# A change to a kernel

A Trainium2 kernel in raw Bass. Each change is traced through the code before it is run; then its result is given, and at the end why.

## The inputs

From the reference program:

~~~python
D_MODEL = 1024
BATCH = 1
SEQ = 512
DEPTH = 1
CONV_WIDTH = 512
CONV_KERNEL = 31
N_HEADS = 8
HEAD_K = 64
HEAD_V = 64
KEY_DIM = N_HEADS * HEAD_K
VAL_DIM = N_HEADS * HEAD_V
SHORT_CONV = 4
CHUNK = 64
N_GROUPS = 4
EXPERTS_PER_GROUP = 8
N_EXPERTS = N_GROUPS * EXPERTS_PER_GROUP
TOP_K = 2
D_EXPERT = 256
EPS = 1e-6
IN_SPLITS = (2 * CONV_WIDTH, KEY_DIM, KEY_DIM, VAL_DIM, VAL_DIM, N_HEADS, N_HEADS, D_MODEL, D_MODEL)
D_IN = 2 * CONV_WIDTH + 2 * KEY_DIM + 2 * VAL_DIM + 2 * N_HEADS + 2 * D_MODEL
kernel_name = 'hybrid_conformer_gdn_hiermoe'
_drawn_inputs = setup_inputs
def setup_inputs(seed: int = 0) -> dict:
    key = jax.random.key(seed)
    ks = jax.random.split(key, 24)
    L = DEPTH
    def nrm(k, shape, scale):
        return jax.random.normal(k, shape, dtype=jnp.float32) * scale
    def gain(k, shape):
        return 1.0 + 0.01 * jax.random.normal(k, shape, dtype=jnp.float32)
    dt = jnp.exp(jax.random.uniform(ks[12], (L, N_HEADS), minval=np.log(1e-3), maxval=np.log(1e-1)))
    return {
        'x': nrm(ks[0], (BATCH, SEQ, D_MODEL), 1.0),
        'norm_mix_gain': gain(ks[1], (L, D_MODEL)),
        'w_in': nrm(ks[2], (L, D_MODEL, D_IN), D_MODEL ** -0.5),
        'conv_dw_w': nrm(ks[3], (L, CONV_KERNEL, CONV_WIDTH), CONV_KERNEL ** -0.5),
        'conv_dw_b': nrm(ks[4], (L, CONV_WIDTH), 0.01),
        'conv_ln_gain': gain(ks[5], (L, CONV_WIDTH)),
        'conv_ln_bias': nrm(ks[6], (L, CONV_WIDTH), 0.01),
        'w_conv_out': nrm(ks[7], (L, CONV_WIDTH, D_MODEL), CONV_WIDTH ** -0.5),
        'gdn_conv_w': nrm(ks[8], (L, SHORT_CONV, 2 * KEY_DIM + VAL_DIM), SHORT_CONV ** -0.5),
        'gdn_a_log': jnp.log(jax.random.uniform(ks[9], (L, N_HEADS), minval=1.0, maxval=16.0)),
        'gdn_dt_bias': jnp.log(jnp.expm1(dt)),
        'gdn_norm_gain': gain(ks[10], (L, HEAD_V)),
        'w_gdn_out': nrm(ks[11], (L, VAL_DIM, D_MODEL), VAL_DIM ** -0.5),
        'w_out': nrm(ks[13], (L, D_MODEL, D_MODEL), D_MODEL ** -0.5),
        'norm_ffn_gain': gain(ks[14], (L, D_MODEL)),
        'w_router_group': nrm(ks[15], (L, D_MODEL, N_GROUPS), D_MODEL ** -0.5),
        'b_router_group': nrm(ks[16], (L, N_GROUPS), 0.01),
        'w_router_expert': nrm(ks[17], (L, D_MODEL, N_EXPERTS), D_MODEL ** -0.5),
        'b_router_expert': nrm(ks[18], (L, N_EXPERTS), 0.01),
        'w_expert_gate': nrm(ks[19], (L, N_EXPERTS, D_MODEL, D_EXPERT), D_MODEL ** -0.5),
        'w_expert_up': nrm(ks[20], (L, N_EXPERTS, D_MODEL, D_EXPERT), D_MODEL ** -0.5),
        'w_expert_down': nrm(ks[21], (L, N_EXPERTS, D_EXPERT, D_MODEL), D_EXPERT ** -0.5),
        'final_norm_gain': gain(ks[22], (D_MODEL,)),
    }
def setup_inputs(seed=0):
    import zlib
    import numpy as np
    out = dict(_drawn_inputs(seed))
    spreads = {}
    factors = {'norm_mix_gain': 3.958,
     'conv_dw_b': 3.702,
     'conv_ln_gain': 5.928,
     'conv_ln_bias': 6.505,
     'gdn_norm_gain': 3.866,
     'norm_ffn_gain': 3.301,
     'b_router_group': 5.264,
     'b_router_expert': 3.43,
     'final_norm_gain': 5.655}
    for name, (base, spread) in spreads.items():
        noise = np.random.default_rng([zlib.crc32(name.encode()), seed]).standard_normal(out[name].shape)
        drawn = base * np.exp(spread * noise) if base else spread * noise
        out[name] = __import__('jax').numpy.asarray(drawn.astype(out[name].dtype))
    for name, factor in factors.items():
        out[name] = (out[name] * factor).astype(out[name].dtype)
    return out
~~~

## The kernel

This version passes the check below. Parts that the changes do not touch are left out, as marked.

~~~python
from contextlib import ExitStack
# ... lines 2 to 7 stand in the diff
AX = mybir.AxisListType
P = 128
EPS = 1e-6
NEG = -1e30
class Signals:
    def __init__(self, nc, ctx):
        self.nc, self.ctx, self.sems, self.count = nc, ctx, {}, {}
    def __getitem__(self, name):
        if name not in self.sems:
            self.sems[name] = self.ctx.enter_context(self.nc.semaphore(name))
        return self.sems[name]
    def tell(self, ins, name, by=1):
# ... lines 20 to 26 stand in the diff
    CW = a["w_conv_out"].shape[1]
    TAPS = a["conv_dw_w"].shape[1]
    CF = CW // P
    H = a["gdn_a_log"].shape[1]
    VD = a["w_gdn_out"].shape[1]
    DK = VD // H
    NP = H // 2
    ST = a["gdn_conv_w"].shape[1]
    NG = a["w_router_group"].shape[2]
    NE = a["w_router_expert"].shape[2]
    EG = NE // NG
    DE = a["w_expert_gate"].shape[3]
    JE = DE // P
    HALF = 512
    NH2 = D // HALF
    WSLOT = KT * HALF
    ESLOT = 3 * KT * DE
    UN = 4
    LV = 7
    GRP = 4
    NR = NG + NE
    C_CONV, C_Q = 0, 2 * CW
    C_K, C_V, C_ZG = C_Q + VD, C_Q + 2 * VD, C_Q + 3 * VD
    C_AB = C_Q + 4 * VD
    C_GC, C_GD = C_AB + 2 * H, C_AB + 2 * H + D
    with ExitStack() as ctx:
        S = Signals(nc, ctx)
        tell = S.tell
        def wait(eng, name, n):
            if not isinstance(n, int) or n > 0:
# ... lines 57 to 63 stand in the diff
            top[0] += n
            assert top[0] <= ARENA, top[0]
            return top[0] - n
        def at(off, *shape):
            n = 1
            for s in shape:
                n *= s
            v = arena[:, off:off + n]
            if len(shape) == 1:
                return v
            names = "abcd"[:len(shape)]
            return v.rearrange(f"p ({' '.join(names)}) -> p {' '.join(names)}", **dict(zip(names[1:], shape[1:])))
        R_HT = take(KT * T)
        R_RING = take(3 * WSLOT)
        R_SIG = take(2 * KT * T)
        R_EXP = take(0)
        R_QK = take(2 * NP * T)
        R_VTOK = take(NT * VD)
        R_KDEC = take(NT * VD)
        R_QKT = take(H * T)
        R_U = take(H * T)
        R_ZG = take(NT * VD)
        assert top[0] - R_EXP >= 3 * ESLOT
# ... lines 87 to 104 stand in the diff
        vtok = at(R_VTOK, NT, VD)
        kdec = at(R_KDEC, NT, VD)
# ... lines 107 to 123 left out
        ident = at(take(P), P)
# ... lines 125 to 132 left out
        g1 = at(take(KT), KT)
        wab = at(take(KT * 2 * H), KT, 2 * H)
        absb = at(take(NT * 2 * H), NT, 2 * H)
        alog = at(take(H), H)
        dtb = at(take(H), H)
        gng = at(take(DK), DK)
# ... lines 139 to 141 left out
        beta, gt, y_sp, sp_a, sp_b, gcum, glast, eg, egl, kds, nk, nq, rk, rq, brk, brk2 = (tok() for _ in range(16))
# ... lines 143 to 146 left out
        ssq = tok()
        oss = at(take(NT * H), NT, H)
# ... lines 149 to 155 stand in the diff
        ysb = [at(R_RING + ESLOT + i * D, D) for i in range(2)]
        R_S2 = R_RING + 2 * WSLOT
# ... lines 158 to 184 left out
        zero = at(R_ZG, D)
        gath = [at(R_EXP + i * D, D) for i in range(2 * NT)]
        bank = [ctx.enter_context(nc.psum_tensor(f"bank{i}", [P, 512], F32))[:, :] for i in range(8)]
        def bc(ap, shape):
            return ap.to_broadcast(shape)
        def heads(v):
            return v.rearrange("p (h d) -> p h d", h=H)
        def per_head(s, c):
            return bc(s[:, c, :].unsqueeze(2), [P, H, DK])
# ... lines 194 to 200 stand in the diff
                  ("wgo", a["w_gdn_out"][0].rearrange("(f p) n -> p f n", p=P)),
# ... lines 202 to 207 stand in the diff
            used = [None] * 8
            nxt = [0]
            held = []
            def begin(name, freed_by, b=None):
                if b is None:
                    if nxt[0] % 8 in held:
                        nxt[0] += 1
                    b = nxt[0] % 8
                    nxt[0] += 1
                if used[b] is not None:
                    wait(pe, *used[b])
                used[b] = freed_by
                jobs[name] = [b, None, None]
                return bank[b]
            def end(ins, name, fam):
                n = tell(ins, fam)
# ... lines 224 to 230 stand in the diff
                    ins = pe.transpose(b[:, c * P:(c + 1) * P], xs[:, c, :].rearrange("p (q k) -> p k q", k=KT)[:, k, :],
                                       ident)
# ... lines 233 to 236 left out
            for i in range(CF):
                pe.transpose(b[:, i * NS:(i + 1) * NS], dwstage[0:NS, i * P:(i + 1) * P], ident[0:NS, 0:NS])
            for f in range(3 * NP):
# ... lines 240 to 264 stand in the diff
                    ins = pe.transpose(b[:, c * P:(c + 1) * P], src[:, p, c * P:(c + 1) * P], ident)
# ... lines 266 to 271 stand in the diff
            pe.matmul(b[:, 0:SC], triu, gt.rearrange("p a b -> p (a b)"), start=True, stop=True)
            ins = pe.matmul(b[:, SC:2 * SC], ones, gt.rearrange("p a b -> p (a b)"), start=True, stop=True)
# ... lines 274 to 280 left out
                proj("v", f, ("qkv", 2 * NP + f), ("pad_ready", 2 * NP + f + 1), "qkv_mm")
            for p in range(NP):
# ... lines 283 to 302 stand in the diff
                wait(pe, "gb_ready", h + 1)
# ... lines 304 to 316 left out
            for grp in range(H // GRP):
# ... lines 318 to 326 left out
                for lv in range(1, LV):
# ... lines 328 to 340 left out
                    for h in hh:
# ... lines 342 to 344 left out
                        last = lv == LV - 1
# ... lines 346 to 360 left out
                    for h in hh:
# ... lines 362 to 365 left out
                        for c in range(NT):
                            ins = pe.transpose(b[:, c * P:(c + 1) * P], Tm[:, q, c, :], ident)
# ... lines 368 to 376 stand in the diff
                if c > 0:
                    b = begin(("KS", c), ("st_ready", 2 * c - 1))
                    wait(pe, "S_ready", 2 * c)
# ... lines 380 to 386 stand in the diff
                wait(pe, "r_ready", c)
# ... lines 388 to 407 left out
                wait(pe, "qk_ready", NT * H)
                for h in range(H):
                    ins = pe.matmul(b[:, h * DK:(h + 1) * DK], qkT[:, h, c, :], vn[:, h * DK:(h + 1) * DK], start=True,
# ... lines 411 to 418 stand in the diff
                    ins = pe.transpose(b[:, p * P:(p + 1) * P], o_s[:, p * P:(p + 1) * P], ident)
                end(ins, ("oT", c), "oT_tr")
            b = begin("mean", ("xc_ready", CF))
            wait(pe, "dw_done", CF)
# ... lines 423 to 456 stand in the diff
                    wait(pe, "h2_ready", c + 1)
# ... lines 458 to 472 left out
            for c in range(NT):
# ... lines 474 to 485 stand in the diff
                    h2_tile(c - 1)
# ... lines 487 to 576 left out
        def ready(eng, name):
            b, fam, n = jobs[name]
            wait(eng, fam, n)
            return bank[b]
        @block.sync
        def _(sp):
# ... lines 583 to 585 left out
            sp.dma_start(g1, a["norm_mix_gain"][0].rearrange("(p k) -> p k", k=KT)).then_inc(S["ld_small"], 16)
            sp.dma_start(dwstage[0:TAPS, :], a["conv_dw_w"][0]).then_inc(S["ld_stage"], 16)
            for i, n in enumerate(("conv_dw_b", "conv_ln_gain", "conv_ln_bias")):
                sp.dma_start(dwstage[TAPS + i:TAPS + i + 1, :], a[n]).then_inc(S["ld_stage"], 16)
            sp.dma_start(gcstage[0:ST, :], a["gdn_conv_w"][0]).then_inc(S["ld_stage"], 16)
# ... lines 591 to 606 stand in the diff
            wgd = a["w_expert_gate"][0].rearrange("(g j) (p k) n -> g j p k n", j=UN, k=KT)
# ... lines 608 to 610 left out
            def expert(g, j):
# ... lines 612 to 631 stand in the diff
                sp.dma_start(hs[j][0:CAP, :], shv[0, j]).then_inc(S[f"ld_h{j}"], 16)
            with sp.Fori(1, NE // UN) as g:
                for j in range(UN):
                    e = g * UN + j
                    sp.wait_ge(S["ex_tr"], 2 * (e - UN) + 2)
                    sp.dma_start(hs[j][0:CAP, :], shv[g, j]).then_inc(S[f"ld_h{j}"], 16)
# ... lines 638 to 654 left out
        def _(gp):
            n_chain = [0]
            def link(ins):
                n_chain[0] += 1
                ins.then_inc(S["pool_chain"], 1)
                gp.wait_ge(S["pool_chain"], n_chain[0])
# ... lines 661 to 679 left out
            gp.wait_ge(S["consts"], 5)
# ... lines 681 to 685 left out
            gp.memset(Sst, 0.0).then_inc(S["consts"], 1)
# ... lines 687 to 698 stand in the diff
                    wait(gp, "G_mm", h - 1)
                gp.tensor_copy(gb[h % 2], bc(gt[:, :, h:h + 1], [P, NT, P])).then_inc(S["gb_ready"], 1)
            wait(gp, "ktok_copied", NP)
            wait(gp, "kds_ready", 1)
# ... lines 703 to 708 stand in the diff
            gbc(1)
            gp.wait_ge(S["ld_small"], 64)
            for c in range(NT):
# ... lines 712 to 717 stand in the diff
                for q in range(GRP):
# ... lines 719 to 722 left out
                    if grp > 0:
                        wait(gp, "X_mm", grp * (LV - 1) * GRP)
                    link(masked(h, 0, q, U[:, h, :, :]))
                    gp.tensor_tensor(U[:, h, :, :], bc(ident.unsqueeze(1), [P, NT, P]), U[:, h, :, :],
                                     ALU.subtract).then_inc(S["U0_ready"], 1)
                for lv in range(1, LV):
                    for q in range(GRP):
# ... lines 730 to 735 stand in the diff
            gp.dma_start(rbias[:, 0:NG], a["b_router_group"][0].partition_broadcast(P)).then_inc(S["ld_rbias"], 16)
            gp.dma_start(rbias[:, NG:NR], a["b_router_expert"][0].partition_broadcast(P)).then_inc(S["ld_rbias"], 16)
            gp.iota(desc, [[0, NT], [-1, NE]], NE, 0, allow_small_or_imprecise_dtypes=True).then_inc(S["rconst"], 1)
            gp.iota(descg, [[0, NT], [-1, NG]], NG, 0, allow_small_or_imprecise_dtypes=True).then_inc(S["rconst"], 1)
            gp.iota(iota_c, [[0, NT], [CAP, NE]], 0, 0, allow_small_or_imprecise_dtypes=True).then_inc(S["rconst"], 1)
            gp.wait_ge(S["idx_ready"], 1)
            gp.wait_ge(S["zeroed"], 16 * (NE * CAP // P))
# ... lines 743 to 758 left out
            for c in range(NT):
                for r in range(2):
                    gp.indirect_dma_start(out=gath[2 * c + r], out_offset=None, in_=sorted_y,
                                          in_offset=bass.IndirectOffsetOnAxis(ap=slot_idx[:, c, r, 1:2], axis=0),
                                          bounds_check=NE * CAP - 1, oob_is_err=False).then_inc(S[f"ld_y{c}"], 16)
        @block.scalar
        def _(act):
# ... lines 766 to 771 left out
            act.wait_ge(S["ss"], NT)
# ... lines 773 to 794 stand in the diff
                tell(act.activation(dst, cacc[f % 3], ACT.Silu), "silu_ready")
            def squares(name, n):
                src = ready(act, name)
                if n >= 2:
                    act.wait_ge(S["ss_done"], n - 1)
# ... lines 800 to 809 stand in the diff
            act.activation(kds, kds, ACT.Exp).then_inc(S["exps"], 1)
            act.activation(egl, glast, ACT.Exp).then_inc(S["exps"], 1)
# ... lines 812 to 827 left out
            act.activation(nq, ssq, ACT.Sqrt, scale=float(DK), bias=epsb64).then_inc(S["norms"], 1)
            for i in range(CF):
                src = ready(act, ("cb", i))
# ... lines 831 to 837 stand in the diff
                hh = range(grp * GRP, (grp + 1) * GRP)
                for h in hh:
                    act.wait_ge(S["diff_ready"], NT * (h + 1))
                    act.activation(dec[h % 2], dec[h % 2], ACT.Exp).then_inc(S["dec_ready"], 1)
# ... lines 842 to 854 left out
            act.wait_ge(S["U_ready"], H)
            act.wait_ge(S["D_mm"], H * (LV - 1))
            gates = [(g, m) for g in range(2) for m in range(KT)]
            def gate(upto):
# ... lines 859 to 874 stand in the diff
                act.activation(ors[:, c, :], oss[:, c, :], ACT.Sqrt, scale=1.0 / DK, bias=epsb).then_inc(S["ors"], 1)
# ... lines 876 to 893 stand in the diff
            def h2T_copy(c):
# ... lines 895 to 898 left out
            for c in range(NT):
# ... lines 900 to 904 left out
                act.activation(sm["ss2"][:, c:c + 1], sm["ss2"][:, c:c + 1], ACT.Sqrt, scale=1.0 / D,
                               bias=epsb).then_inc(S["rms2"], 1)
# ... lines 907 to 950 left out
            for c in range(NT):
# ... lines 952 to 956 left out
                act.activation(sm["r3"][:, c:c + 1], sm["ss3"][:, c:c + 1], ACT.Sqrt, scale=1.0 / D,
                               bias=epsb).then_inc(S["rms3"], 1)
        @block.vector
        def _(v):
            n_chain = [0]
            def link(ins):
                n_chain[0] += 1
                ins.then_inc(S["dve_chain"], 1)
                v.wait_ge(S["dve_chain"], n_chain[0])
            TT, TS, STT = v.tensor_tensor, v.tensor_scalar, v.scalar_tensor_tensor
# ... lines 967 to 969 left out
            link(v.reciprocal(sm["r1"], sm["ss1"]))
# ... lines 971 to 991 stand in the diff
                v.wait_ge(S["pad_ready"], f + 1)
                if f >= 3:
                    v.wait_ge(S["silu_ready"], f - 2)
                link(TS(cacc[f % 3], pad[f % 3][:, 0:T], par[:, w0:w0 + 1], None, ALU.mult))
                for t in range(1, ST):
                    ins = STT(out=cacc[f % 3], in0=pad[f % 3][:, t:t + T], scalar=par[:, w0 + t:w0 + t + 1],
                              in1=cacc[f % 3], op0=ALU.mult, op1=ALU.add)
                    if t < ST - 1:
# ... lines 1000 to 1010 stand in the diff
            tell(v.tensor_copy(glast.rearrange("p a b -> p (a b)"), b[:, SC:2 * SC]), "gcum_ready")
# ... lines 1012 to 1019 left out
            v.wait_ge(S["beta_ready"], 1)
# ... lines 1021 to 1063 left out
            for grp in range(H // GRP):
                hh = range(grp * GRP, (grp + 1) * GRP)
                for h in hh:
# ... lines 1067 to 1073 left out
                    kk = ready(v, ("KK", h))
# ... lines 1075 to 1122 left out
                            tell(v.tensor_copy(dst, src[rs, :, DK * r:DK * r + DK]), "S_ready")
# ... lines 1124 to 1316 left out
CAP = 96
def kernel(**inputs):
# ... lines 1319 to 1322 left out
    arrays, args = {}, {}
    for name in _INS:
        v = np.ascontiguousarray(inputs[name])
        arrays[f"in_{name}_dram"] = v
        args[name] = nc.dram_tensor(f"in_{name}_dram", v.shape, mybir.dt.from_np(v.dtype), kind="ExternalInput").ap()
    shape = inputs["x"].shape
    out = nc.dram_tensor("out_0_dram", shape, F32, kind="ExternalOutput").ap()
# ... lines 1330 to 1335 stand in the diff
~~~

## The check

Each version is built for the chip and then run in the instruction-level simulator with its race detector on. The run must end, and the outputs must be finite and agree with the reference within bounds. A version can fail by a data race, a semaphore race, a deadlock, NaN or inf, wrong values, a read of memory that it has not written, or a refusal by the build. The simulator fills memory that was never written with NaN and refuses most reads of bytes that still belong to an earlier tile. The race detector takes semaphore waits and drains, with what follows from them, as order. Queue order serves between TensorE's matmuls and transposes, except in the row-tile case below; on another engine it does not order a compute instruction's write after an earlier compute instruction's read, whatever the distance. It also counts as data races, when nothing orders them, two engines on one PSUM bank and 32-partition quadrant, reads included; two matmuls from different row tiles of one tiling mode into one bank and quadrant; and two Pool instructions in which different Q7 cores both read or both write the same 16 partitions, the cores being counted from each operand's start partition. A wait on an engine's compute instruction covers its earlier compute instructions. Most reads of SBUF or PSUM bytes last written under another tensor's name are refused, padding included.

## Change 1, to the kernel above

~~~diff
--- before.py
+++ after.py
@@ -2,6 +2,7 @@
 import concourse.bass as bass
 from concourse import mybir
 F32 = mybir.dt.float32
+FR = mybir.dt.float32r
 I32 = mybir.dt.int32
 ACT = mybir.ActivationFunctionType
 ALU = mybir.AluOpType
@@ -20,7 +21,7 @@
         ins.then_inc(self[name], by)
         self.count[name] = self.count.get(name, 0) + by
         return self.count[name]
-def hybrid_layer(nc, a, out, sorted_h, sorted_y, CAP):
+def hybrid_layer(nc, a, out, sorted_h, sorted_y, low_h, CAP):
     _, T, D = a["x"].shape
     KT = D // P
     NT = T // P
@@ -57,7 +58,6 @@
                 eng.wait_ge(S[name], n)
         top = [0]
         ARENA = 52800
-        arena = ctx.enter_context(nc.sbuf_tensor("arena", [P, ARENA], F32))
         slot_idx = ctx.enter_context(nc.sbuf_tensor("slot_idx", [P, NT, 2, 2], I32))
         flag_i = ctx.enter_context(nc.sbuf_tensor("flag_i", [1, 1], I32))
         def take(n):
@@ -87,18 +87,37 @@
         R_UP = take(CF * (T + TAPS - 1))
         R_ACC = take(CF * T)
         R_TMP = take(4 * T)
-        hT = at(R_HT, KT, T)
+        def parts(name, off, *shape):
+            n = 1
+            for d in shape:
+                n *= d
+            with ExitStack() as below:
+                if off > 0:
+                    below.enter_context(nc.sbuf_tensor(f"{name}_below", [P, off], F32))
+                v = below.enter_context(nc.sbuf_tensor(name, [P, n], FR))[:, :]
+            names = "abcd"[:len(shape)]
+            return v.rearrange(f"p ({' '.join(names)}) -> p {' '.join(names)}", **dict(zip(names[1:], shape[1:])))
+        h_hi = parts("h_hi", R_HT, KT, T)
+        h_lo = parts("h_lo", R_SIG + KT * T, KT, T)
+        WP = KT * P
+        NSL = 4
+        o_parts = [R_RING + 2 * WSLOT, R_RING + 2 * WSLOT + 2 * WP, R_U, R_U + 2 * WP]
+        w_hi = [parts(f"w_hi{i}", o, WP) for i, o in enumerate(o_parts)]
+        w_lo = [parts(f"w_lo{i}", o + WP, WP) for i, o in enumerate(o_parts)]
+        ab_hi = parts("ab_hi", R_ZG + D + T, KT, 2 * H)
+        ab_lo = parts("ab_lo", R_ZG + D + T + KT * 2 * H, KT, 2 * H)
+        arena = ctx.enter_context(nc.sbuf_tensor("arena", [P, ARENA], F32))
         x1 = at(R_HT, NT, D)
-        wring = [at(R_RING + i * WSLOT, KT, HALF) for i in range(3)]
         xs = at(R_SIG, NT, D)
-        dwstage = at(R_SIG + NT * D, CW)
-        gcstage = at(R_SIG + NT * D + CW, 3 * VD)
+        dwstage = at(R_KDEC, CW)
+        gcstage = at(R_VTOK, 3 * VD)
+        abT = at(R_ZG + D, T)
         vT = at(R_SIG, NP, T)
         Tm = at(R_SIG, GRP, NT, P)
         Xm = at(R_SIG + GRP * T, GRP, NT, P)
         MT = at(R_SIG + 2 * GRP * T, GRP, NT, P)
         BT = at(R_SIG + 3 * GRP * T, GRP, NT, P)
-        sig = [at(R_SIG, KT, T), at(R_SIG + KT * T, KT, T)]
+        sig = [at(R_SIG, KT, T), at(R_QKT, KT, T)]
         yT = sig[0]
         kT = at(R_QK, NP, T)
         qT = at(R_QK + NP * T, NP, T)
@@ -149,7 +168,7 @@
         ors = at(take(NT * H), NT, H)
         sm = {n: at(take(NT), NT) for n in ("ss1", "r1", "ss2", "r2", "ss3", "r3", "gm", "gs", "gp", "m1", "m2", "w1",
                                             "w2", "tt", "p1", "p2", "s1", "s2", "v1", "v2", "ix", "mx")}
-        eslot = [R_EXP + i * ESLOT for i in (1, 2, 0)] + [R_RING]
+        eslot = [R_EXP + i * ESLOT for i in (1, 0, 2)] + [R_RING]
         wg = [at(o, KT, DE) for o in eslot]
         wu = [at(o + KT * DE, KT, DE) for o in eslot]
         wd = [at(o + 2 * KT * DE, JE, D) for o in eslot]
@@ -194,7 +213,7 @@
         jobs = {}
         win = a["w_in"][0].rearrange("(p k) n -> p k n", k=KT)
         chunks = [("k", win[:, :, C_K:C_K + VD]), ("q", win[:, :, C_Q:C_Q + VD]), ("v", win[:, :, C_V:C_V + VD]),
-                  ("cb", win[:, :, CW:2 * CW]), ("ca", win[:, :, 0:CW]), ("zg", win[:, :, C_ZG:C_ZG + VD]),
+                  ("glu0", None), ("glu1", None), ("zg", win[:, :, C_ZG:C_ZG + VD]),
                   ("gc0", win[:, :, C_GC:C_GC + HALF]), ("gc1", win[:, :, C_GC + HALF:C_GC + D]),
                   ("gd0", win[:, :, C_GD:C_GD + HALF]), ("gd1", win[:, :, C_GD + HALF:C_GD + D]),
                   ("wco", a["w_conv_out"][0].rearrange("(f p) n -> p f n", p=P)),
@@ -202,6 +221,33 @@
                   ("wo0", a["w_out"][0].rearrange("(k p) n -> p k n", p=P)[:, :, 0:HALF]),
                   ("wo1", a["w_out"][0].rearrange("(k p) n -> p k n", p=P)[:, :, HALF:D])]
         cidx = {n: i for i, (n, _) in enumerate(chunks)}
+        NWIN = cidx["wco"]
+        NPC = WSLOT // WP
+        place, arrived = {}, {}
+        for n in range(NWIN):
+            loads = 16 * (n // 2 + 1) + (16 if n >= cidx["glu0"] else 0)
+            place[n], arrived[n] = R_RING + (n % 2) * WSLOT, (f"ld_w{n % 2}", loads)
+        place[cidx["wco"]], arrived[cidx["wco"]] = R_QK, ("ld_w2", 16)
+        place[cidx["wgo"]], arrived[cidx["wgo"]] = R_RING, ("ld_w0", 16 * (NWIN // 2 + 2))
+        place[cidx["wo0"]], arrived[cidx["wo0"]] = R_RING + WSLOT, ("ld_w1", 16 * (NWIN // 2 + 2))
+        place[cidx["wo1"]], arrived[cidx["wo1"]] = R_U, ("ld_w2", 32)
+        FIRST_GATE = cidx["gc0"] * NPC
+        def pslot(s):
+            return s % NSL if s < FIRST_GATE else s % 2
+        def raw(s):
+            w = at(place[s // NPC], KT, HALF)
+            i = s % NPC
+            if s // NPC == cidx["zg"]:
+                return w[:, i * KT // NPC:(i + 1) * KT // NPC, :]
+            return w[:, :, i * P:(i + 1) * P]
+        def as_raw(v, s):
+            return v.rearrange("p (k n) -> p k n", n=HALF if s // NPC == cidx["zg"] else P)
+        def lo_done(s):
+            return ("w_lo_v", s + 1) if s < NPC else ("w_lo_p", s - NPC + 1)
+        def slot_user(s):
+            if s < NSL:
+                return None
+            return s - NSL if s < FIRST_GATE else (s - 4 if s < FIRST_GATE + 2 else s - 2)
         block = ctx.enter_context(nc.Block())
         @block.tensor
         def _(pe):
@@ -224,7 +270,7 @@
                 jobs[name][1:] = [fam, n]
             wait(pe, "consts", 2)
             for k in range(KT):
-                b = begin(("hT", k), ("hT_act" if k % 2 == 0 else "hT_dve", k // 2 + 1))
+                b = begin(("hT", k), ("h_lo", k + 1))
                 for c in range(NT):
                     if k == 0:
                         wait(pe, "xs_ready", c + 1)
@@ -240,25 +286,28 @@
                 o = CF * NS + f * ST
                 ins = pe.transpose(b[:, o:o + ST], gcstage[0:ST, f * P:(f + 1) * P], ident[0:ST, 0:ST])
             end(ins, "par", "setup_mm")
-            wait(pe, "hT_act", KT // 2)
-            wait(pe, "hT_dve", KT // 2)
-            b = begin("ab", ("setup_ready", 2))
-            wait(pe, "ld_ab", 16)
-            for c in range(NT):
-                for k in range(KT):
-                    ins = pe.matmul(b[:, c * 2 * H:(c + 1) * 2 * H], hT[:, k, c * P:(c + 1) * P], wab[:, k, :],
-                                    start=(k == 0), stop=(k == KT - 1))
-            end(ins, "ab", "setup_mm")
+            def split_product(o, w_parts, x_parts, first, last):
+                (wh, wl), (xh, xl) = w_parts, x_parts
+                pe.matmul(o, wh, xh, start=first, stop=False)
+                pe.matmul(o, wh, xl, start=False, stop=False)
+                return pe.matmul(o, wl, xh, start=False, stop=last)
+            b = begin("abT", ("h_hi", KT + 2))
+            wait(pe, "h_lo", KT)
+            wait(pe, "h_lo", KT + 1)
+            for k in range(KT):
+                ins = split_product(b[0:2 * H, :], (ab_hi[:, k, :], ab_lo[:, k, :]), (h_hi[:, k, :], h_lo[:, k, :]),
+                                    k == 0, k == KT - 1)
+            end(ins, "abT", "setup_mm")
             def proj(chunk, f, name, freed_by, fam):
                 b = begin(name, freed_by)
-                n = cidx[chunk]
-                wait(pe, f"ld_w{n % 3}", 16 * (n // 3 + 1))
+                s = cidx[chunk] * NPC + f
+                wait(pe, *lo_done(s))
+                wh, wl = (as_raw(w[pslot(s)], s) for w in (w_hi, w_lo))
                 for k in range(KT):
-                    ins = pe.matmul(b[:], wring[n % 3][:, k, f * P:(f + 1) * P], hT[:, k, :], start=(k == 0),
-                                    stop=(k == KT - 1))
+                    ins = split_product(b[:], (wh[:, k, :], wl[:, k, :]), (h_hi[:, k, :], h_lo[:, k, :]), k == 0,
+                                        k == KT - 1)
                 end(ins, name, fam)
-                if f == NP - 1:
-                    jobs[("w", n)] = (fam, S.count[fam])
+                jobs[("w", s)] = (fam, S.count[fam])
             def tok_tr(src, p, name, freed_by, fam):
                 b = begin(name, freed_by)
                 for c in range(NT):
@@ -266,6 +315,13 @@
                 end(ins, name, fam)
             for f in range(NP):
                 proj("k", f, ("qkv", f), ("pad_ready", f + 1), "qkv_mm")
+                if f == 0:
+                    b = begin("ab", ("setup_ready", 2))
+                    wait(pe, "h_hi", KT + 2)
+                    for c in range(NT):
+                        ins = pe.transpose(b[:, c * 2 * H:(c + 1) * 2 * H], abT[0:2 * H, c * P:(c + 1) * P],
+                                           ident[0:2 * H, 0:2 * H])
+                    end(ins, "ab", "setup_mm")
             b = begin("gcum", ("gcum_ready", 2))
             wait(pe, "g_ready", 1)
             wait(pe, "consts", 7)
@@ -283,20 +339,27 @@
                 wait(pe, "silu_ready", NP + p + 1)
                 tok_tr(qT, p, ("qtok", p), ("sq_ready", NP + p + 1), "tok_tr")
             for f in range(CF):
-                proj("cb", f, ("cb", f), ("glu_sig", f + 1), "glu_mm")
-                proj("ca", f, ("ca", f), ("glu_ready", f + 1), "glu_mm")
+                proj("glu0", 2 * f, ("ca", f), ("glu_ready", f + 1), "glu_mm")
+                proj("glu0", 2 * f + 1, ("cb", f), ("glu_sig", f + 1), "glu_mm")
             for p in range(NP):
                 wait(pe, "silu_ready", 2 * NP + p + 1)
                 tok_tr(vT, p, ("vtok", p), ("vtok_ready", p + 1), "vtok_tr")
-            n = cidx["zg"]
-            wait(pe, f"ld_w{n % 3}", 16 * (n // 3 + 1))
-            for c in range(NT):
-                b = begin(("zg", c), ("zg_silu", c + 1))
-                for k in range(KT):
-                    ins = pe.matmul(b[:], hT[:, k, c * P:(c + 1) * P], wring[n % 3][:, k, :], start=(k == 0),
-                                    stop=(k == KT - 1))
-                end(ins, ("zg", c), "zg_mm")
-            jobs[("w", n)] = ("zg_mm", NT)
+            zb = [begin(("zg", c), ("zg_silu", c + 1)) for c in range(NT)]
+            for i in range(NPC):
+                s = cidx["zg"] * NPC + i
+                wait(pe, *lo_done(s))
+                wh, wl = (as_raw(w[pslot(s)], s) for w in (w_hi, w_lo))
+                for c in range(NT):
+                    cs = slice(c * P, (c + 1) * P)
+                    for kk in range(KT // NPC):
+                        k = i * KT // NPC + kk
+                        ins = split_product(zb[c][:], (h_hi[:, k, cs], h_lo[:, k, cs]), (wh[:, kk, :], wl[:, kk, :]),
+                                            k == 0, k == KT - 1)
+                    if i == NPC - 1:
+                        end(ins, ("zg", c), "zg_mm")
+                if i < NPC - 1:
+                    jobs[("w", s)] = ("zg_mm", tell(ins, "zg_mm"))
+            jobs[("w", s)] = ("zg_mm", S.count["zg_mm"])
             def prep(h):
                 t, r = h // 2, slice(DK * (h % 2), DK * (h % 2) + DK)
                 b = begin(("G", h), ("diff_ready", NT * (h + 1)))
@@ -368,9 +431,9 @@
                         end(ins, ("TT", h, lv), "gram_mm")
             gates = [(g, m) for g in range(2) for m in range(KT)]
             def gate():
-                if not gates:
-                    return
                 g, m = gates.pop(0)
+                if len(gates) == 2 * KT - 1:
+                    wait(pe, "ld_hlo", 16)
                 proj(f"g{'cd'[g]}{m // NP}", m % NP, ("gate", g, m), ("gate_ready", g * KT + m + 1), "gate_mm")
             for c in range(NT):
                 cs = slice(c * P, (c + 1) * P)
@@ -380,7 +443,6 @@
                     for p in range(NP):
                         ins = pe.matmul(b[:, p * P:(p + 1) * P], kT[:, p, cs], Sst[:, p, :], start=True, stop=True)
                     end(ins, ("KS", c), "scan_mm")
-                    gate()
                 b = begin(("VN", c), ("vn_ready", c + 1))
                 wait(pe, "U_ready", H)
                 wait(pe, "vtok_ready", NP)
@@ -411,8 +473,6 @@
                                     stop=True)
                 end(ins, ("OV", c), "OV_mm")
                 gate()
-                if c > 0:
-                    gate()
                 b = begin(("oT", c), ("oT_ready", c + 1))
                 wait(pe, "og_ready", c + 1)
                 for p in range(NP):
@@ -423,34 +483,34 @@
             for i in range(CF):
                 ins = pe.matmul(b[:], mean_w, acc[:, i, :], start=(i == 0), stop=(i == CF - 1))
             end(ins, "mean", "scan_mm")
-            while gates:
-                gate()
+            gate()
+            gate()
             b = begin("var", ("sd_ready", 1))
             for i in range(CF):
                 wait(pe, "lsq_ready", i + 1)
                 ins = pe.matmul(b[:], mean_w, lsq[i % 2], start=(i == 0), stop=(i == CF - 1))
                 tell(ins, "var_mm")
             jobs["var"][1:] = ["var_mm", CF]
+            while gates:
+                gate()
             n = cidx["wco"]
-            wait(pe, f"ld_w{n % 3}", 16 * (n // 3 + 1))
+            wait(pe, *arrived[n])
             wait(pe, "u_ready", CF)
-            wco = at(R_RING + (n % 3) * WSLOT, CF, D)
+            wco = at(place[n], CF, D)
             for m in range(KT):
                 b = begin(("yc", m), ("yc_ready", m + 1))
                 for f in range(CF):
                     ins = pe.matmul(b[:], wco[:, f, m * P:(m + 1) * P], acc[:, f, :], start=(f == 0), stop=(f == CF - 1))
                 end(ins, ("yc", m), "yc_mm")
-            jobs[("w", n)] = ("yc_mm", KT)
             n = cidx["wgo"]
-            wait(pe, f"ld_w{n % 3}", 16 * (n // 3 + 1))
+            wait(pe, *arrived[n])
             wait(pe, "oT_ready", NT)
-            wgo = at(R_RING + (n % 3) * WSLOT, NP, D)
+            wgo = at(place[n], NP, D)
             for m in range(KT):
                 b = begin(("yd", m), ("yd_ready", m + 1))
                 for f in range(NP):
                     ins = pe.matmul(b[:], wgo[:, f, m * P:(m + 1) * P], oT[:, f, :, :], start=(f == 0), stop=(f == NP - 1))
                 end(ins, ("yd", m), "yd_mm")
-            jobs[("w", n)] = ("yd_mm", KT)
             def h2_tile(c):
                 for half in range(2):
                     b = begin(("h2T", c, half), ("h2T_ready", 2 * c + half + 1))
@@ -474,12 +534,12 @@
                 for hf in range(NH2):
                     n = cidx[f"wo{hf}"]
                     if c == 0:
-                        wait(pe, f"ld_w{n % 3}", 16 * (n // 3 + 1))
+                        wait(pe, *arrived[n])
                     b = begin(("wo", c, hf), ("x1_ready", c * NH2 + hf + 1))
                     for m in range(KT):
                         if hf == 0 and c == 0:
                             wait(pe, "y_ready", m + 1)
-                        ins = pe.matmul(b[:], yT[:, m, c * P:(c + 1) * P], wring[n % 3][:, m, :], start=(m == 0),
+                        ins = pe.matmul(b[:], yT[:, m, c * P:(c + 1) * P], at(place[n], KT, HALF)[:, m, :], start=(m == 0),
                                         stop=(m == KT - 1))
                     end(ins, ("wo", c, hf), "wo_mm")
                 if c > 0:
@@ -591,16 +651,36 @@
             sp.dma_start(wab, win[:, :, C_AB:C_AB + 2 * H]).then_inc(S["ld_ab"], 16)
             def load(n):
                 src = chunks[n][1]
-                dst = at(R_RING + (n % 3) * WSLOT, src.shape[1], src.shape[2])
-                if n >= 3:
-                    wait(sp, *jobs[("w", n - 3)])
-                sp.dma_start(dst, src).then_inc(S[f"ld_w{n % 3}"], 16)
+                if src is None:
+                    w = at(place[n], KT, 2, 2, P)
+                    for side in range(2):
+                        o = C_CONV + side * CW + (n - cidx["glu0"]) * 2 * P
+                        sp.dma_start(w[:, :, :, side, :], win[:, :, o:o + 2 * P].rearrange("p k (f n) -> p k f n", n=P))\
+                            .then_inc(S[arrived[n][0]], 16)
+                    return
+                sp.dma_start(at(place[n], src.shape[1], src.shape[2]), src).then_inc(S[arrived[n][0]], 16)
             load(0)
-            sp.dma_start(alog, a["gdn_a_log"][0].partition_broadcast(P)).then_inc(S["ld_small"], 16)
-            sp.dma_start(dtb, a["gdn_dt_bias"][0].partition_broadcast(P)).then_inc(S["ld_small"], 16)
-            sp.dma_start(gng, a["gdn_norm_gain"][0].partition_broadcast(P)).then_inc(S["ld_small"], 16)
-            for n in range(1, 12):
+            load(1)
+            for dst, name in ((alog, "gdn_a_log"), (dtb, "gdn_dt_bias"), (gng, "gdn_norm_gain")):
+                sp.dma_start(dst, a[name][0].partition_broadcast(P)).then_inc(S["ld_small"], 16)
+            zeros = list(range(NE * CAP // P))
+            wait(sp, "consts", 7)
+            for n in range(2, NWIN):
+                if n == 4:
+                    wait(sp, "h_lo", KT)
+                    sp.dma_start(low_h, h_lo.rearrange("p k n -> p (k n)").bitcast(F32)).then_inc(S["st_hlo"], 16)
+                for i in zeros[:8]:
+                    sp.dma_start(sorted_h[i * P:(i + 1) * P, :], zero).then_inc(S["zeroed"], 16)
+                zeros = zeros[8:]
+                wait(sp, *lo_done((n - 1) * NPC - 1))
                 load(n)
+            wait(sp, *jobs[("QS", NT - 1)][1:])
+            load(cidx["wco"])
+            wait(sp, *lo_done((cidx["gd0"] + 1) * NPC - 1))
+            load(cidx["wgo"])
+            wait(sp, *lo_done((cidx["gd1"] + 1) * NPC - 1))
+            load(cidx["wo0"])
+            load(cidx["wo1"])
             wait(sp, "gate_mm", 2 * KT)
             for c in range(NT):
                 sp.dma_start(x1[:, c, :], xv[c]).then_inc(S[f"ld_x{c}"], 16)
@@ -612,20 +692,15 @@
                 sp.dma_start(wg[j], wgd[g, j]).then_inc(S[f"ld_e{j}"], 16)
                 sp.dma_start(wu[j], wud[g, j]).then_inc(S[f"ld_e{j}"], 16)
                 sp.dma_start(wd[j], wdd[g, j]).then_inc(S[f"ld_e{j}"], 16)
-            for n in (12, 13):
-                load(n)
-            wait(sp, "OV_mm", NT)
-            wait(sp, "og_ready", NT)
-            wait(sp, "S_ready", 2 * (NT - 1))
-            for j in range(2):
-                expert(0, j)
-            wait(sp, *jobs[("w", cidx["wgo"])])
             sp.dma_start(gain2, a["norm_ffn_gain"][0].partition_broadcast(P)).then_inc(S["ld_part2"], 16)
             sp.dma_start(gain3, a["final_norm_gain"].partition_broadcast(P)).then_inc(S["ld_part2"], 16)
             sp.dma_start(wr[:, :, 0:NG], a["w_router_group"][0].rearrange("(p k) n -> p k n", k=KT)).then_inc(S["ld_part2"], 16)
             sp.dma_start(wr[:, :, NG:NR], a["w_router_expert"][0].rearrange("(p k) n -> p k n", k=KT)).then_inc(S["ld_part2"], 16)
+            wait(sp, "yd_ready", KT)
+            expert(0, 0)
+            expert(0, 1)
+            wait(sp, "wo_mm", 2 * NT)
             expert(0, 2)
-            wait(sp, "wo_mm", 2 * NT)
             expert(0, 3)
             wait(sp, "scattered", 16 * 2 * NT)
             for j in range(UN):
@@ -687,12 +762,14 @@
             for i in range(3):
                 link(gp.memset(pad[i][:, 0:ST - 1], 0.0))
             gp.memset(zero, 0.0).then_inc(S["consts"], 1)
-            gp.wait_ge(S["consts"], 7)
             for i in range(CF):
                 gp.memset(upad[:, i, 0:TAPS - 1], 0.0).then_inc(S["upad_zero"], 1)
-            gp.wait_ge(S["g_ready"], 1)
-            for i in range(NE * CAP // P):
-                gp.dma_start(sorted_h[i * P:(i + 1) * P, :], zero).then_inc(S["zeroed"], 16)
+            def lo_part(s):
+                gp.wait_ge(S["w_hi"], s + 1)
+                gp.tensor_tensor(as_raw(w_lo[pslot(s)], s), raw(s), as_raw(w_hi[pslot(s)], s).bitcast(F32), ALU.subtract)\
+                    .then_inc(S["w_lo_p"], 1)
+            for s in range(NPC, 4 * NPC):
+                lo_part(s)
             gp.wait_ge(S["g_ready"], 1)
             def gbc(h):
                 if h >= 2:
@@ -703,6 +780,8 @@
             for c in range(NT):
                 gp.tensor_tensor(heads(kdec[:, c, :]), heads(kdec[:, c, :]), per_head(kds, c), ALU.mult)\
                     .then_inc(S["kdec_ready"], 1)
+            for s in range(4 * NPC, FIRST_GATE):
+                lo_part(s)
             gp.wait_ge(S["ss_done"], 2 * NP)
             gp.wait_ge(S["glu_ready"], CF)
             gbc(0)
@@ -712,6 +791,8 @@
                 wait(gp, "zg_silu", c + 1)
                 gp.tensor_tensor(heads(zgs[:, c, :]), heads(zgs[:, c, :]),
                                  bc(gng.unsqueeze(1), [P, H, DK]), ALU.mult).then_inc(S["zg_ready"], 1)
+            for s in range(FIRST_GATE, FIRST_GATE + 2):
+                lo_part(s)
             def masked(h, lv, q, buf):
                 return gp.tensor_tensor(buf, MT[:, q, :, :], bc(lmask[:, lv, :].unsqueeze(1), [P, NT, P]), ALU.mult)
             for grp in range(H // GRP):
@@ -730,6 +811,12 @@
                         h = grp * GRP + q
                         wait(gp, "X_mm", (grp * (LV - 1) + lv - 2) * GRP + q + 1 if lv > 1 else grp * (LV - 1) * GRP)
                         masked(h, lv, q, BT[:, q, :, :]).then_inc(S["BT_ready"], 1)
+            wait(gp, "st_hlo", 16)
+            wait(gp, "X_mm", H * (LV - 1))
+            gp.wait_ge(S["BT_ready"], H * (LV - 1))
+            gp.dma_start(h_lo.rearrange("p k n -> p (k n)"), low_h).then_inc(S["ld_hlo"], 16)
+            for s in range(FIRST_GATE + 2, NWIN * NPC):
+                lo_part(s)
             gp.wait_ge(S["u_ready"], CF)
             gp.wait_ge(S["og_ready"], NT)
             gp.wait_ge(S["oT_tr"], NT)
@@ -773,22 +860,34 @@
             act.wait_ge(S["eps_ready"], 1)
             act.activation(sm["ss1"], sm["ss1"], ACT.Sqrt, scale=1.0 / D, bias=epsb).then_inc(S["norms"], 1)
             act.wait_ge(S["ld_small"], 64)
-            for k in range(0, KT, 2):
-                tell(act.activation(hT[:, k, :], ready(act, ("hT", k))[:], ACT.Copy, scale=g1[:, k:k + 1]), "hT_act")
-            act.wait_ge(S["ld_small"], 64)
-            act.activation(alog, alog, ACT.Exp).then_inc(S["sp"], 1)
-            act.wait_ge(S["y_sp"], 1)
-            act.activation(sp_a, y_sp, ACT.Abs).then_inc(S["sp"], 1)
-            act.wait_ge(S["sp"], 2)
-            act.activation(sp_a, sp_a, ACT.Exp, scale=-1.0).then_inc(S["sp"], 1)
-            act.wait_ge(S["sp"], 3)
-            act.activation(sp_a, sp_a, ACT.Ln, bias=1.0).then_inc(S["sp"], 1)
-            act.activation(beta, absb[:, :, 0:H], ACT.Sigmoid).then_inc(S["beta_ready"], 1)
+            for k in range(KT):
+                tell(act.activation(h_hi[:, k, :], ready(act, ("hT", k))[:], ACT.Copy, scale=g1[:, k:k + 1]), "h_hi")
+            def hi_part(s):
+                wait(act, *arrived[s // NPC])
+                if slot_user(s) is not None:
+                    wait(act, *jobs[("w", slot_user(s))])
+                act.activation(as_raw(w_hi[pslot(s)], s), raw(s), ACT.Copy).then_inc(S["w_hi"], 1)
+            act.wait_ge(S["ld_ab"], 16)
+            act.activation(ab_hi, wab, ACT.Copy).then_inc(S["h_hi"], 1)
+            for s in range(NSL):
+                hi_part(s)
+            tell(act.activation(abT[0:2 * H, :], ready(act, "abT")[0:2 * H, :], ACT.Copy), "h_hi")
+            def softplus():
+                act.wait_ge(S["ld_small"], 64)
+                act.activation(alog, alog, ACT.Exp).then_inc(S["sp"], 1)
+                act.wait_ge(S["y_sp"], 1)
+                act.activation(sp_a, y_sp, ACT.Abs).then_inc(S["sp"], 1)
+                act.wait_ge(S["sp"], 2)
+                act.activation(sp_a, sp_a, ACT.Exp, scale=-1.0).then_inc(S["sp"], 1)
+                act.wait_ge(S["sp"], 3)
+                act.activation(sp_a, sp_a, ACT.Ln, bias=1.0).then_inc(S["sp"], 1)
+                act.activation(beta, absb[:, :, 0:H], ACT.Sigmoid).then_inc(S["beta_ready"], 1)
             def pad_copy(f):
                 src = ready(act, ("qkv", f))
                 if f >= 3:
                     act.wait_ge(S["tap_done"], f - 2)
                 tell(act.activation(pad[f % 3][:, ST - 1:], src[:], ACT.Copy), "pad_ready")
+                hi_part(f + NSL)
             def silu_out(f):
                 dst = (kT, qT, vT)[f // NP][:, f % NP, :]
                 act.wait_ge(S["tap_done"], f + 1)
@@ -800,10 +899,11 @@
                 tell(act.activation(sq[n % 2], src.rearrange("p (c h d) -> p c h d", c=NT, h=2), ACT.Square), "sq_ready")
                 return src
             for f in range(NP + 1):
-                if f < NP + 1:
-                    pad_copy(f)
+                pad_copy(f)
                 if f > 0:
                     silu_out(f - 1)
+                if f == 1:
+                    softplus()
             act.wait_ge(S["gcum_ready"], 2)
             act.wait_ge(S["gdiff"], 1)
             act.activation(eg, gcum, ACT.Exp).then_inc(S["exps"], 1)
@@ -831,7 +931,11 @@
                 if i >= 2:
                     act.wait_ge(S["glu_ready"], i - 1)
                 tell(act.activation(sgl[i % 2], src[:], ACT.Sigmoid), "glu_sig")
+                for j in range(2):
+                    hi_part(3 * NPC + 2 * i + j + NSL)
             act.wait_ge(S["zeroed"], 16 * (NE * CAP // P))
+            hi_part(FIRST_GATE)
+            hi_part(FIRST_GATE + 1)
             for c in range(NT):
                 tell(act.activation(zgs[:, c, :], ready(act, ("zg", c))[:], ACT.Silu), "zg_silu")
             for grp in range(H // GRP):
@@ -859,16 +963,15 @@
                 while gates and len(gates) > 2 * KT - upto:
                     g, m = gates.pop(0)
                     tell(act.activation(sig[g][:, m, :], ready(act, ("gate", g, m))[:], ACT.Sigmoid), "gate_ready")
+                    s = FIRST_GATE + 2 + g * KT + m
+                    if s < NWIN * NPC:
+                        hi_part(s)
             done = [0]
             def more(n):
                 done[0] += n
                 gate(done[0])
             for c in range(NT):
-                if c > 0:
-                    more(1)
                 more(2)
-                if c > 0:
-                    more(1)
                 act.wait_ge(S["o_ready"], c + 1)
                 act.activation(rbuf, o_t, ACT.Square).then_inc(S["osq"], 1)
                 act.wait_ge(S["oss"], c + 1)
@@ -876,18 +979,20 @@
                 src = ready(act, ("oT", c))
                 tell(act.activation(oTc[c], src.rearrange("p (f n) -> p f n", f=NP), ACT.Copy),
                      "oT_ready")
-            more(2 * KT)
+            more(2)
             for i in range(CF):
                 act.wait_ge(S["xc_ready"], i + 1)
                 if i >= 2:
                     act.wait_ge(S["var_mm"], i - 1)
                 act.activation(lsq[i % 2], acc[:, i, :], ACT.Square).then_inc(S["lsq_ready"], 1)
             tell(act.activation(lnv, ready(act, "var")[:], ACT.Sqrt, bias=epsb), "sd_ready")
+            more(2)
             for i in range(CF):
                 act.wait_ge(S["xn_ready"], i + 1)
                 o = i * (TAPS + 3)
                 act.activation(acc[:, i, :], acc[:, i, :], ACT.Silu, scale=par[:, o + TAPS + 1:o + TAPS + 2],
                                bias=par[:, o + TAPS + 2:o + TAPS + 3]).then_inc(S["u_ready"], 1)
+            more(2 * KT)
             junk = at(o2, D)
             act.wait_ge(S["yc_mm"], KT)
             act.wait_ge(S["yd_ready"], KT)
@@ -971,21 +1076,19 @@
             for c in range(NT):
                 TS(xs[:, c, :], xs[:, c, :], sm["r1"][:, c:c + 1], None, ALU.mult).then_inc(S["xs_ready"], 1)
             v.wait_ge(S["ld_small"], 64)
-            for k in range(1, KT, 2):
-                tell(TS(hT[:, k, :], ready(v, ("hT", k))[:], g1[:, k:k + 1], None, ALU.mult), "hT_dve")
+            for k in range(KT):
+                src = ready(v, ("hT", k))
+                v.wait_ge(S["h_hi"], k + 1)
+                tell(STT(out=h_lo[:, k, :], in0=src[:], scalar=g1[:, k:k + 1], in1=h_hi[:, k, :].bitcast(F32),
+                         op0=ALU.mult, op1=ALU.subtract), "h_lo")
+            v.wait_ge(S["h_hi"], KT + 1)
+            TT(ab_lo, wab, ab_hi.bitcast(F32), ALU.subtract).then_inc(S["h_lo"], 1)
+            for s in range(NPC):
+                v.wait_ge(S["w_hi"], s + 1)
+                TT(as_raw(w_lo[pslot(s)], s), raw(s), as_raw(w_hi[pslot(s)], s).bitcast(F32), ALU.subtract)\
+                    .then_inc(S["w_lo_v"], 1)
             NS = TAPS + 3
             tell(v.tensor_copy(par, ready(v, "par")[:, 0:par.shape[1]]), "setup_ready")
-            tell(v.tensor_copy(absb.rearrange("p a b -> p (a b)"), ready(v, "ab")[:, 0:NT * 2 * H]), "setup_ready")
-            v.wait_ge(S["setup_ready"], 2)
-            v.wait_ge(S["ld_small"], 64)
-            tell(TT(y_sp, absb[:, :, H:2 * H], bc(dtb.unsqueeze(1), [P, NT, H]), ALU.add), "y_sp")
-            v.wait_ge(S["y_sp"], 1)
-            link(TS(sp_b, y_sp, 0.0, None, ALU.max))
-            v.wait_ge(S["sp"], 4)
-            link(TT(sp_b, sp_b, sp_a, ALU.add))
-            v.wait_ge(S["sp"], 1)
-            link(TS(sp_b, sp_b, -1.0, None, ALU.mult))
-            TT(gt, sp_b, bc(alog.unsqueeze(1), [P, NT, H]), ALU.mult).then_inc(S["g_ready"], 1)
             def conv(f):
                 ff = (NP, 0, 2 * NP)[f // NP] + f % NP
                 w0 = CF * NS + ff * ST
@@ -1000,11 +1103,24 @@
                         link(ins)
                     else:
                         tell(ins, "tap_done")
+            v.wait_ge(S["consts"], 7)
+            v.wait_ge(S["setup_ready"], 1)
+            conv(0)
+            tell(v.tensor_copy(absb.rearrange("p a b -> p (a b)"), ready(v, "ab")[:, 0:NT * 2 * H]), "setup_ready")
+            v.wait_ge(S["setup_ready"], 2)
+            v.wait_ge(S["ld_small"], 64)
+            tell(TT(y_sp, absb[:, :, H:2 * H], bc(dtb.unsqueeze(1), [P, NT, H]), ALU.add), "y_sp")
+            v.wait_ge(S["y_sp"], 1)
+            link(TS(sp_b, y_sp, 0.0, None, ALU.max))
+            v.wait_ge(S["sp"], 4)
+            link(TT(sp_b, sp_b, sp_a, ALU.add))
+            v.wait_ge(S["sp"], 1)
+            link(TS(sp_b, sp_b, -1.0, None, ALU.mult))
+            TT(gt, sp_b, bc(alog.unsqueeze(1), [P, NT, H]), ALU.mult).then_inc(S["g_ready"], 1)
             def sumsq(n, dst, p):
                 v.wait_ge(S["sq_ready"], n + 1)
                 tell(v.tensor_reduce(dst[:, :, 2 * p:2 * p + 2], sq[n % 2], AX.X, ALU.add), "ss_done")
-            v.wait_ge(S["consts"], 7)
-            for f in range(NP):
+            for f in range(1, NP):
                 conv(f)
             b = ready(v, "gcum")
             tell(v.tensor_copy(gcum.rearrange("p a b -> p (a b)"), b[:, 0:SC]), "gcum_ready")
@@ -1330,6 +1446,7 @@
     ne = inputs["w_router_expert"].shape[2]
     sorted_h = nc.dram_tensor("sorted_h", (ne * CAP, shape[2]), F32, kind="Internal").ap()
     sorted_y = nc.dram_tensor("sorted_y", (ne * CAP, shape[2]), F32, kind="Internal").ap()
-    hybrid_layer(nc, args, out, sorted_h, sorted_y, CAP)
+    low_h = nc.dram_tensor("low_h", (P, shape[2] // P * shape[1]), F32, kind="Internal").ap()
+    hybrid_layer(nc, args, out, sorted_h, sorted_y, low_h, CAP)
     r = run_bass_kernel_spmd(nc, [arrays], core_ids=[0])
     return r.results[0]["out_0_dram"]
~~~

### Trace

1. Inventory, in diff order.
- `FR` and the `low_h` argument are added, and the arena is created later.
- `parts()` makes float32r tensors over arena addresses: `h_hi`, `h_lo`, four `w_hi`/`w_lo` slots, `ab_hi`/`ab_lo`.
- `dwstage`, `gcstage`, `abT`, `sig[1]` and the `eslot` order change.
- Chunks become glu0/glu1; `place`, `arrived`, `pslot`, `slot_user` and `lo_done` are new.
- TensorE: split products, an `abT` product with transposes back, zg over four banks, new gate positions.
- SP: new loads, zeroing of `sorted_h`, the store of `h_lo` to `low_h` (`st_hlo`), expert loads moved.
- Pool: `lo_part`, and the reload of `h_lo` (`ld_hlo`).
- ScalarE: `h_hi`, `hi_part`, `abT`, softplus moved. VectorE: `h_lo`, `ab_lo`, the first low parts, `conv(0)` earlier.

2. Addresses in fp32 columns: R_HT 0, R_RING 4096, R_SIG 16384, R_EXP = R_QK 24576, R_VTOK 28672, R_KDEC 30720, R_QKT 32768, R_U 36864, R_ZG 40960, R_UP 43008. `h_hi` is 0..4096 and `h_lo` 20480..24576. Weight parts are 12288..16384 and 36864..40960. `abT` is 41984..42496, `ab_hi` to 42624, `ab_lo` to 42752, below 43008. `zero` ends at 41984. Raw weights use only 4096..12288 before the gates end, so no part overlaps them.

3. Operands. Both matmul sides of `split_product` are float32r, written by ScalarE, VectorE or Pool under the same names. Reads by `.bitcast(F32)` keep the name. The reload `gp.dma_start(h_lo..., low_h)` has an F32 source and a float32r destination, hence a cast; the Trainium skill's DMA page ties casts to GpSimd, which issues it. The SP store is F32 to F32. Pool touches no PSUM.

4. Can `h_hi`/`h_lo` counts miss? ScalarE gives `h_hi` 8, then 9 for `ab_hi`, then 10 for `abT`. `tell` would return 9 for the last, but that return is unused, and TensorE waits for KT + 2 = 10. VectorE gives `h_lo` 8, then 9, which TensorE awaits. Every step matches.

5. Slots. For s=0..23 the slot is s%4 and the previous user s-4. s=24 takes slot 0, user 20; s=25 slot 1, user 21; s=26 slot 0, user 24; s=39 slot 1, user 37. `hi_part` waits for that user's matmul, which itself waited on `lo_done`. The low writer waits `w_hi` >= s+1, so the old low part is released too. Slots 2 and 3 end with s=22, 23; Pool writes U only after its four `zg_silu` waits.

6. Raw loads. `load(n)` waits `lo_done((n-1)*NPC-1)`: n=2 waits `w_lo_v` 4, n=9 waits the last piece of chunk 7. Counts: `ld_w1` is 16 after n=1, 48 after glu0's two DMAs, 64 after zg. The formula gives 16*2+16=48 and 16*3+16=64. `ld_w0` is 64 after glu1, 96 after n=8, 112 after wgo, as in `arrived`. Each next increment follows a wait already passed.

7. Does zeroing stall anything? NE*CAP/P = 24 DMAs are issued at n=2, 3, 4, eight each. SP waits `consts` 7 first, and ScalarE awaits all 384 before overwriting `zero` through `zgs`. That closes it.

8. Next, the spilled `h_lo`. SP issues at n=4:
`sp.dma_start(low_h, h_lo...bitcast(F32)).then_inc(S["st_hlo"], 16)`
This reads columns 20480..24576. The same columns are then `MT` (20480..22528) and `BT` (22528..24576). Which line orders those writes after the DMA's read? The only wait is Pool's `wait(gp, "st_hlo", 16)`, printed after the whole group loop. Inside that loop, `masked(h, lv, q, BT[:, q, :, :]).then_inc(S["BT_ready"], 1)` has already run 48 times.

9. Could other waits reach it indirectly? The first BT write, grp 0, lv 1, q 0, follows `zg_silu` 4, which follows matmuls on chunk 5, hence `ld_w1` 64 and earlier loads. `load(4)` to `load(9)` are issued by SP after the store, but SP does not wait `st_hlo` between them; their semaphores are `ld_w0` and `ld_w1`. Issuing a later DMA says nothing about completion of the store. The Trainium skill on DMA says nothing orders DMAs across the 16 engines, and that the completion semaphore is the ordering an author has. Its narrower statement, that a later descriptor's completion implies an earlier one's finished read, holds only within one queue of one engine. For whole DMAs it would need the later one to run on every engine that the first one uses, as with equal engine spreads, and the detector counts semaphore waits. The TensorE products of the zg stage order only TensorE's reads of `h_lo`, not the DMA's. VectorE's MT lines are left out, but Pool's BT writes alone suffice. The suspicion stands.

10. The reload's side: `st_hlo` 16, all `X_mm` and all `BT_ready` precede it, and TensorE waits `ld_hlo` 16 at the first gate. The DRAM round trip is ordered.

11. `ld_w2` now carries both wco (wanted at 16) and wo1 (wanted at 32). SP issues wo1 after `lo_done(39)`, with no wait on wco's arrival. TensorE's `wait(pe, *arrived[n])` for wco comes after gate s=39, which needs the same `lo_done(39)`. So wo1's increments can be in flight at the wait for 16, and a mixture can meet it. The Trainium skill's DMA page warns of exactly this sharing. This is a second fault, later in the run.

12. Late reuse. wco at R_QK waits the last QS product. `sig[1]` at R_QKT starts with gate 8; ScalarE's four `more(2)` calls use up gates 0..7 first. `expert(0,0)` on 30720..36864 and `expert(0,1)` on 24576..30720 follow `yd_ready` 8, after wco's and `sig[1]`'s readers. `expert(0,2)` and `(0,3)` follow `wo_mm` 8. wgo left ring slot 2, so the dropped wait on its product before the gain loads is covered by `gate_mm` 16.

13. Hang check on ScalarE: `hi_part(4)` waits for projection 0, which needs the parts made before it. `hi_part(39)` waits gate s=37, whose low part needs only `w_hi` 38. No cycle is visible.

14. Weighing: the store of `h_lo` has no completion wait before `BT` is written over it, on every schedule, in the group stage. The shared `ld_w2` wait comes much later. The forecast is a data race on columns 22528..24576, met first. The remaining doubt is whether later waits on the same SP queue are credited as covering the store.

Verdict before the run: it fails with a data race (chance of passing: 21 in 100).

### Result

The version failed with a semaphore race.

~~~text
SemaphoreRace: PE (I-2521) waits for semaphore $158 ld_w2 >= 16, which can be met by SP (I-3651) (incremented it to 16) and also by SP (I-3656) (incremented it to 32): on hardware the wait may pass after either.
~~~

## Trying a fix

Step 11 found this: `ld_w2` counts wco to 16 (I-3651) and wo1 to 32 (I-3656), while PE's I-2521 waits for 16. A repair can order wo1's increment after wco's completion. SP can wait for `arrived[cidx["wco"]]` before `load(cidx["wo1"])`, keeping both counts.

~~~diff
--- before.py
+++ after.py
@@ -681,4 +681,5 @@
             wait(sp, *lo_done((cidx["gd1"] + 1) * NPC - 1))
             load(cidx["wo0"])
+            wait(sp, *arrived[cidx["wco"]])
             load(cidx["wo1"])
             wait(sp, "gate_mm", 2 * KT)
~~~

With the wait, wo1 is issued only after all 16 wco increments, so none of its own can help meet TensorE's wait. The wco load is issued earlier and needs nothing from wo1, so no deadlock follows, and no count changes. The `h_lo` store remains a risk: its safety rests on later SP loads sharing its rings, where their writes follow its reads. A data race there, or elsewhere behind this message, could still show. Chance of passing: 77 in 100.

The patched version failed with a data race.

~~~text
RaceCondition: Single-core race (core 0)
WRITE(arena) without proper synchronization with prior op READ(arena) which is DVE instruction #449, but this WRITE is only synchronized with DVE instructions through #448. The current op is SDMA packets on HWDGE queue of SP (qSPDynamicHW) engines 0,1,2,3,4,5,6,7,8,9,10,11,12,13,14,15 (#65 on engine 0).
Prior Instruction I-5952 : DVE TensorTensor wait:S[yd_ready]>=8 out=[dt.float32@arena_set+19968:[[52800, 128], [1, 512]]] in=[dt.float32@arena_set+19968:[[52800, 128], [1, 512]], dt.float32@arena_set+36352:[[52800, 128], [1, 512]]] op=AluOpType.add  update:S[y_ready]++1
[cut]
~~~

### A second try, on top of the first

The first fault is gone; this one was hidden behind it. The prior operation, DVE #449 (I-5952), waits for `yd_ready` 8, adds columns 36352..36863 into 19968..20479 and raises `y_ready`. These are the last blocks of `sig[1]`, moved by change 1 to R_QKT 32768, and of `yT`. The message is cut before the SP write's address. By the arithmetic it is `expert(0, 0)`: its slot is 30720..36864, and its `wd` starts at 30720 + 4096 = 34816. Change 1's `wait(sp, "yd_ready", KT)` covers DVE only through #448, the likely last increment of `yd_ready`, and not the following add. The repair can wait for the add's own signal: `y_ready` at KT, the count that TensorE also awaits. The later expert loads wait for `wo_mm`, which already implies it.

~~~diff
--- before.py
+++ after.py
@@ -698,5 +698,5 @@
             sp.dma_start(wr[:, :, 0:NG], a["w_router_group"][0].rearrange("(p k) n -> p k n", k=KT)).then_inc(S["ld_part2"], 16)
             sp.dma_start(wr[:, :, NG:NR], a["w_router_expert"][0].rearrange("(p k) n -> p k n", k=KT)).then_inc(S["ld_part2"], 16)
-            wait(sp, "yd_ready", KT)
+            wait(sp, "y_ready", KT)
             expert(0, 0)
             expert(0, 1)
~~~

The last of the eight adds raises `y_ready` to 8, and waiting on it covers every earlier VectorE instruction, the `yd_ready` ones included. `expert(0, 0)` and `expert(0, 1)` then start after all reads of `sig[1]` and wco. The adds need no expert weights, so SP cannot deadlock. The run got past the `h_lo` store and the gates without a report. What remains is a fault in the expert stage or an error in the values. Chance of passing: 84 in 100.

The patched version passed the check.

The run confirms that both waits together satisfy the check; the patched version was not run on a chip. The patch cures both faults. The new line gives up the overlap of the wo1 load with wco's completion, which a separate semaphore for wo1 would keep. The `y_ready` wait starts the first expert loads after the last add, as the overwrite requires. That the eighth `yd_ready` increment is #448 rests on left-out lines.

## Why change 1 failed

First fault: a DMA's 16 counts come from engines that finish independently, so two DMAs in flight on one semaphore can meet a wait before the first has fully landed. Before the change, `load` began with `wait(sp, *jobs[("w", n - 3)])`, a product that had itself waited for the slot's earlier load. On a chip TensorE could read unfinished `wco` weights, though likely rarely, because `wco` is issued much earlier (not run).

Second fault: a wait on the signal of an engine's compute instruction covers that instruction and the engine's earlier compute instructions, never a later one, and the add that reads `sig[1]` comes after the signal. Before the change `sig[1]` lay at R_SIG + KT*T, columns 20480..24575, below every `R_EXP` slot. After it, `sig[1]` at 32768 lies wholly inside the slot of `expert(0, 0)`. On a chip the expert weights could overwrite the last block before the add has read it (not run).

The trace in hindsight. Step 11 found the first fault, but step 14 ranked it behind the supposed `h_lo` race of steps 8 and 9. Step 9 named the condition of equal engine spreads and never computed it. The store and `load(4)` both go out on SP with 128 partitions outermost, so each takes k = 16, the same engines and the same queue. Within one ring a later packet's write comes after an earlier packet's read. ScalarE waits for `ld_w0` at 64 for chunk 4 and then signals `w_hi`; Pool awaits that in `lo_part(16)`, before any BT write. So step 8 was wrong to call Pool's `st_hlo` wait the only one that orders the BT writes after the store's read, and the race forecast on BT's columns in step 14 does not exist. The patched version passed with the store unchanged.

Step 12 placed `expert(0,0)` after all readers of `sig[1]` once `yd_ready` is 8. Those readers are not printed, and the first try's run showed that one of them, the last add, comes later. What to look for was a signal raised after the final read, such as `y_ready`, which TensorE awaits for `yT`.

Step 2 said that raw weights use only columns 4096..12288 before the gates end. That is false: `wco` is loaded at 24576 after the last QS product, while gates remain, and `wo1` at 36864 after `lo_done(39)`, possibly before the last gate ends. The latter reuses weight slots 2 and 3, whose last pieces are s=22 and 23.

To carry over. When a change puts two DMA loads on one semaphore and a wait counts only the first, check that the second load's increments are ordered after that wait or after the first load's full count; a wait on the issuing engine between the two loads is one way. When a change moves a buffer under a later load, find, for each engine whose compute instructions read the buffer, a signal raised by its last reader or by a later compute instruction, not by one before it. Before calling an overwrite of a DMA's source a race, check whether a later awaited DMA on the same queue runs on every engine that the first one uses.
